# A change to a kernel

A Trainium2 kernel in raw Bass. Each change is traced through the code before it is run; then its result is given, and at the end why.

## The inputs

From the reference program:

~~~python
D_MODEL = 2048
BATCH = 1
SEQ = 512
DEPTH = 1
N_MIXERS = 4
N_HEADS = 16
HEAD_DIM = D_MODEL // N_HEADS
MLA_HEADS = 16
MLA_Q_LORA = 512
MLA_KV_LORA = 512
MLA_NOPE = 128
MLA_ROPE = 64
MLA_V = 128
ROPE_THETA = 10000.0
HGRN_EXPAND = 128
HGRN_HEADS = D_MODEL // HGRN_EXPAND
HGRN_KDIM = HGRN_EXPAND
HGRN_VDIM = D_MODEL // HGRN_HEADS
HGRN_CHUNK = 64
Q_BLOCK = 128
MOBA_BLOCK = 256
MOBA_TOPK = 3
MOBA_Q_CHUNK = 16
D_FF = 4 * D_MODEL
ALPHA = float((2 * DEPTH) ** 0.25)
BETA = float((8 * DEPTH) ** -0.25)
LN_EPS = 1e-5
RMS_EPS = 1e-6
N_MLA_LAYERS = len(range(0, DEPTH, N_MIXERS))
N_HGRN_LAYERS = len(range(1, DEPTH, N_MIXERS))
N_SB_LAYERS = len(range(2, DEPTH, N_MIXERS))
N_MOBA_LAYERS = len(range(3, DEPTH, N_MIXERS))
kernel_name = "hybrid_mla_hgrn2_stickbreak_moba_deepnorm"
F32 = jnp.float32
_drawn_inputs = setup_inputs
def setup_inputs(seed: int = 0) -> dict:
    key = jax.random.key(seed)
    ks = jax.random.split(key, 20)
    def dense(k, shape, fan_in, scale=1.0):
        return jax.random.normal(k, shape, F32) * (scale * fan_in ** -0.5)
    def gain(k, shape):
        return 1.0 + 0.05 * jax.random.normal(k, shape, F32)
    D = D_MODEL
    mla_in_w = MLA_Q_LORA + MLA_KV_LORA + MLA_ROPE
    return {
        "x": jax.random.normal(ks[0], (BATCH, SEQ, D), F32),
        "mla_w_in": dense(ks[1], (N_MLA_LAYERS, D, mla_in_w), D),
        "mla_q_norm": gain(ks[2], (N_MLA_LAYERS, MLA_Q_LORA)),
        "mla_kv_norm": gain(ks[3], (N_MLA_LAYERS, MLA_KV_LORA)),
        "mla_w_uq": dense(ks[4], (N_MLA_LAYERS, MLA_Q_LORA, MLA_HEADS * (MLA_NOPE + MLA_ROPE)), MLA_Q_LORA),
        "mla_w_ukv": dense(ks[5], (N_MLA_LAYERS, MLA_KV_LORA, MLA_HEADS * (MLA_NOPE + MLA_V)), MLA_KV_LORA),
        "mla_w_o": dense(ks[6], (N_MLA_LAYERS, MLA_HEADS * MLA_V, D), MLA_HEADS * MLA_V, BETA),
        "hgrn_w_in": dense(ks[7], (N_HGRN_LAYERS, D, 4 * D), D),
        "hgrn_lb_logits": 0.1 * jax.random.normal(ks[8], (DEPTH, D), F32),
        "hgrn_o_norm": gain(ks[9], (N_HGRN_LAYERS, D)),
        "hgrn_w_o": dense(ks[10], (N_HGRN_LAYERS, D, D), D, BETA),
        "sb_w_in": dense(ks[11], (N_SB_LAYERS, D, 3 * D), D),
        "sb_w_o": dense(ks[12], (N_SB_LAYERS, D, D), D, BETA),
        "moba_w_in": dense(ks[13], (N_MOBA_LAYERS, D, 3 * D), D),
        "moba_w_o": dense(ks[14], (N_MOBA_LAYERS, D, D), D, BETA),
        "ln_g": gain(ks[15], (DEPTH, 2, D)),
        "ln_b": 0.02 * jax.random.normal(ks[16], (DEPTH, 2, D), F32),
        "mlp_w1": dense(ks[17], (DEPTH, D, D_FF), D),
        "mlp_w2": dense(ks[18], (DEPTH, D_FF, D), D_FF, BETA),
    }
def setup_inputs(seed=0):
    import zlib
    import numpy as np
    out = dict(_drawn_inputs(seed))
    spreads = {}
    factors = {'mla_q_norm': 8.0, 'mla_kv_norm': 8.0}
    for name, (base, spread) in spreads.items():
        noise = np.random.default_rng([zlib.crc32(name.encode()), seed]).standard_normal(out[name].shape)
        drawn = base * np.exp(spread * noise) if base else spread * noise
        out[name] = __import__('jax').numpy.asarray(drawn.astype(out[name].dtype))
    for name, factor in factors.items():
        out[name] = (out[name] * factor).astype(out[name].dtype)
    return out
~~~

## The kernel

This version passes the check below. Parts that the changes do not touch are left out, as marked.

~~~python
import concourse.bass as bass
from concourse import mybir
from contextlib import ExitStack
P = 128
D = 2048
S = 512
KD = D // P
TT = S // P
LORA = 512
KL = LORA // P
HEADS = 16
PAIRS = HEADS // 2
NOPE, ROPE, VDIM = 128, 64, 128
# ... lines 14 to 19 left out
HB = 1024
IN_TILES = 2 * KL + 1
IN_HB = 2 * IN_TILES
QKV_HB = 4
HB_QKV = IN_HB
HB_O = HB_QKV + QKV_HB * PAIRS
O_HB = CG * KD // 2
# ... lines 27 to 32 stand in the diff
SCORE_COLS = 1280
A22, A11, A12, S1, S2, S3, S4 = range(7)
STEP_OF = (A11, A12, S2, S1, S3, S4, A22)
STEPS = 7
# ... lines 37 to 39 left out
HK = KD // 2
# ... lines 41 to 52 left out
LAST_UP_OF_SLOT = tuple(max(u for u in range(STEPS) if UP_SLOT[u] == s) for s in range(SLOTS))
RESIDUAL_FROM = 3
LAST_ORDER = (0, 1, 2, 3, 5, 4, 6)
PIECE = 512
KB = 1024
PLAIN = 2
# ... lines 59 to 71 left out
def mla_mlp_program(nc, xT, x, w, w_up, w_down, const, gain, ln, out):
    f32, f32r = mybir.dt.float32, mybir.dt.float32r
    ALU, ACT, AX = mybir.AluOpType, mybir.ActivationFunctionType, mybir.AxisListType
    with ExitStack() as ctx:
        arena = ctx.enter_context(nc.sbuf_tensor("arena", [P, 53200], f32))
        base = nc.sbuf_base - 53200 * 4
        place = [base]
        def sb(name, shape, dt=f32, at=None):
            size = 4
            for n in shape[1:]:
                size *= n
            if at is None:
                at = place[0]
                place[0] += size
            assert at + size <= base + 53200 * 4, name
            return nc.alloc_sbuf_tensor_at(name, shape, dt, offset=at)
        def sem(name):
            return ctx.enter_context(nc.semaphore(name))
        act_hi, act_lo = sb("act_hi", [P, KD, S], f32r), sb("act_lo", [P, KD, S], f32r)
        mid_hi, mid_lo = sb("mid_hi", [P, 8, S], f32r), sb("mid_lo", [P, 8, S], f32r)
        overlay = place[0]
        assert overlay == base + 96 * KB
        probs = sb("probs", [P, 2, SCORE_COLS])
        pt_hi = sb("pt_hi", [P, 2, SCORE_COLS], f32r)
        pt_lo = sb("pt_lo", [P, 2, SCORE_COLS], f32r)
        load_area = place[0]
        k_hi, k_lo = sb("k_hi", [P, 2, S], f32r), sb("k_lo", [P, 2, S], f32r)
        qr = sb("qr", [P, 2, S], f32r)
        halves = (slice(0, 64), slice(64, 128))
        kr_hi, kr_lo = sb("kr_hi", [P, S], f32r), sb("kr_lo", [P, 2, S], f32r)
        place[0] += 2 * KB
        v_hi, v_lo = sb("v_hi", [P, TT, 2 * VDIM], f32r), sb("v_lo", [P, TT, 2 * VDIM], f32r)
        rot, swap = sb("rot", [P, S]), sb("swap", [P, S])
        rope_table = sb("rope_table", [P, 2 * S])
        rope_cos, rope_sin = rope_table[:, 0:S], rope_table[:, S:2 * S]
        assert place[0] <= base + 164 * KB
        q_hi, q_lo = act_hi[:, HEADS - 2:HEADS, :], act_lo[:, HEADS - 2:HEADS, :]
        x_raw = sb("x_raw", [P, KD, S], at=load_area)
# ... lines 110 to 115 stand in the diff
        table = sb("table", [P, 2 * P])
        ident = table[:, 0:P]
        mask = table[:, P:2 * P]
        ident_r, mask_r = sb("ident_r", [P, P], f32r), sb("mask_r", [P, P], f32r)
        ones = sb("ones", [P, P])
        gains = sb("gains", [P, 8 + 2 * KD])
        small = sb("small", [P, 160])
# ... lines 123 to 131 left out
        rows = sb("rows", [P, TT, D], at=base + 80 * KB)
        up_act = [None] * STEPS
        for step, left in enumerate(STEP_OF):
            up_act[left] = tuple(sb(f"up_{part}{left}", [P, HK, HT], f32r, at=base + (UP_ACT_AT[step] + 8 * i) * KB)
                                 for i, part in enumerate(("hi", "lo")))
        a21 = up_act[S3]
        norm_t = sb("norm_t", [P, KD, 2, HT], at=base + 112 * KB)
        sum_1 = sb("sum_1", [P, HK, HT], at=base + 80 * KB)
        sum_2 = sb("sum_2", [P, HK, HT], at=base + 88 * KB)
        b12, t3, b22_0, b11_0, b21_0, b22_1 = (sb(f"up_{name}", [P, HB], at=base + (148 + 4 * i) * KB)
                                               for i, name in enumerate(("b12", "t3", "b22_0", "b11_0", "b21_0", "b22_1")))
        b11_1, b21_1 = (sb(f"up_{name}_1", [P, HB], at=base + (134 + 4 * i) * KB) for i, name in enumerate(("b11", "b21")))
        b11, b21, b22 = (b11_0, b11_1), (b21_0, b21_1), (b22_0, b22_1)
        hidden = sb("hidden", [P, 8, HT], at=base + 112 * KB)
        h_hi, h_lo = (sb(f"h_{part}", [P, STEPS, HT], f32r, at=base + (120 + 7 * i) * KB)
                      for i, part in enumerate(("hi", "lo")))
        kept = sb("kept", [P, 3, HT], at=base + 144 * KB)
        acc = sb("acc", [P, TT, D], at=base + 80 * KB)
        down_act = [sb(f"down_act{s}", [P, 2, CK, HT], f32r, at=base + DOWN_ACT_AT[s] * KB) for s in range(STEPS)]
        residual = sb("residual", [P, 2, D // 2], at=base + 112 * KB)
        ln_rows = [sb(f"ln_rows{i}", [P, D], at=base + (8, 120)[i] * KB) for i in range(2)]
        d_b12, d_b11, d_b22_0 = (sb(f"d_{name}", [P, 2, HB], at=base + (148 + 8 * i) * KB)
                                 for i, name in enumerate(("b12", "b11", "b22_0")))
        d_b21 = sb("d_b21", [P, 2, HB], at=base + 134 * KB)
        d_t3, d_b22_1 = sb("d_t3", [P, 2, HB], at=base + 56 * KB), sb("d_b22_1", [P, 2, HB], at=base)
        d_b22 = (d_b22_0, d_b22_1)
        rows_kept = nc.dram_tensor("rows_kept", (TT, P, D), f32).ap()
        acts_kept = nc.dram_tensor("acts_kept", (DOWN_CHUNKS, STEPS, P, 2, CK, HT), f32).ap()
# ... lines 160 to 166 stand in the diff
        raw_loaded = [sem(f"raw_loaded{i}") for i in range(RAWS)]
        w_hi_made, w_split, w_used = sem("w_hi_made"), sem("w_split"), sem("w_used")
        x_hi_made, x_split = sem("x_hi_made"), sem("x_split")
        consts_made = sem("consts_made")
        in_done, latent_kept, squared = sem("in_done"), sem("latent_kept"), sem("squared")
        ssq_done, var_made, root_made, dve_chain = sem("ssq_done"), sem("var_made"), sem("root_made"), sem("dve_chain")
        diag_made, inv_spread = sem("diag_made"), sem("inv_spread")
        latent_scaled, latent_hi, latent_split = sem("latent_scaled"), sem("latent_hi"), sem("latent_split")
        rope_done, rope_swapped, rope_cosined = sem("rope_done"), sem("rope_swapped"), sem("rope_cosined")
        rope_sined, rope_rotated, rope_hi, rope_split = sem("rope_sined"), sem("rope_rotated"), sem("rope_hi"), sem("rope_split")
        zeroed = sem("zeroed")
# ... lines 178 to 193 left out
        b11_loaded, b21_loaded, b22_loaded = ([sem(f"{name}_loaded{i}") for i in range(2)] for name in ("b11", "b21", "b22"))
# ... lines 195 to 205 left out
        residual_gained, residual_biased, residual_added = sem("residual_gained"), sem("residual_biased"), sem("residual_added")
        first_gains_loaded, last_gains_loaded = sem("first_gains_loaded"), sem("last_gains_loaded")
        block = ctx.enter_context(nc.Block())
        @block.sync
# ... lines 210 to 222 stand in the diff
                      .then_inc(raw_loaded[s], 16)
            def load_up(buffer, i, role, loaded):
                sp.dma_start(buffer[:, :], w_up[4 * i + role]).then_inc(loaded, 16)
# ... lines 226 to 242 left out
            sp.wait_ge(w_split, N_HB)
# ... lines 244 to 351 left out
            def store_piece(t, i):
                cols = slice(PIECE * i, PIECE * i + PIECE)
                sp.dma_start(out[t][:, cols], acc[:, t, cols]).then_inc(stored[t], 16)
# ... lines 355 to 362 left out
                sp.wait_ge(stored[t], 16 * CG)
        @block.gpsimd
        def _(pool):
            def rest(turn, s):
# ... lines 367 to 373 stand in the diff
                rest(N_HB // SLOTS, s)
            for g in range(2):
                part = slice(4 * g, 4 * g + 4)
                pool.wait_ge(up_act_hi, 3 + g)
                pool.tensor_tensor(up_act[A12][1][:, part, :], norm_t[:, HK + 4 * g:HK + 4 * g + 4, 0, :],
                                   up_act[A12][0][:, part, :].bitcast(f32), ALU.subtract).then_inc(up_act_lo_pool, 1)
            def residual_part(r, h):
                first = D // 2 * (r % 2) + PIECE * h
                return residual[:, r % 2, PIECE * h:PIECE * h + PIECE], slice(first, first + PIECE)
            def beside_evictions(q, i):
                if i == 0:
                    pool.wait_ge(down_lo_b, STEPS * q + 3)
                elif i == 1:
                    pool.wait_ge(down_t_made, 8 * q + 8)
                elif i == 2:
# ... lines 389 to 391 left out
            def gain_residual(q, r, h):
                part, cols = residual_part(r, h)
# ... lines 394 to 397 left out
                pool.tensor_tensor(part, part, ln_rows[0][:, cols], ALU.mult).then_inc(residual_gained, 1)
            def bias_residual(q, r, h):
                part, cols = residual_part(r, h)
                pool.wait_ge(residual_gained, 2 * r + h + 1)
                beside_evictions(q, 2 * h + 1)
                pool.tensor_tensor(part, part, ln_rows[1][:, cols], ALU.add).then_inc(residual_biased, 1)
# ... lines 404 to 410 left out
            for t in range(TT):
                for i in range(CG if t < TT - 1 else 2):
                    part = slice(PIECE * i, PIECE * i + PIECE)
                    pool.wait_ge(gained, CG * t + i + 1)
                    pool.tensor_tensor(acc[:, t, part], acc[:, t, part], ln_rows[1][:, part], ALU.add).then_inc(out_made[t], 1)
        @block.scalar
# ... lines 417 to 439 stand in the diff
                if j == KL:
                    act.wait_ge(ssq_done, 1)
                act.activation(latent[:, j, :], bank[:, j % 2, :], ACT.Copy)
                act.activation(square[:, j % KL, :], bank[:, j % 2, :], ACT.Square).then_inc(latent_kept, 1)
                weights(2 * j + SLOTS + 1)
            def root_of(n, cols=slice(0, TT)):
                act.wait_ge(var_made, n + 1)
                act.activation(root[:, cols], ssq[:, cols], ACT.Sqrt).then_inc(root_made, 1)
            def latent_his(g):
                for j in range(KL * g, KL * g + KL):
                    act.wait_ge(latent_scaled, j + 1)
                    act.activation(mid_hi[:, j, :], latent[:, j, :], ACT.Copy).then_inc(latent_hi, 1)
            def rope_swap(r):
# ... lines 453 to 455 left out
                for q in range(4):
                    last = act.activation(swap[32 * q:32 * q + 32, :],
                                          bank[32 * (q ^ 1):32 * (q ^ 1) + 32, 0 if r is KEY else 6, :], ACT.Copy)
# ... lines 459 to 469 left out
            weights(HB_QKV + 2)
            latent_his(1)
            rope_swap(KEY)
            weights(HB_QKV + 3)
            def key_rope_hi():
                act.wait_ge(rope_rotated, 1)
                act.activation(kr_hi[:, :], rot[:, :], ACT.Copy).then_inc(rope_hi, 1)
            def proj_copy(pair, m, dst, b):
                act.wait_ge(proj_done, 6 * pair + m + 1)
                act.activation(dst, bank[:, b, :], ACT.Copy).then_inc(proj_hi, 1)
            def query(pair, h):
                proj_copy(pair, h, q_hi[:, h, :], 6 + h)
            def rope_query(pair):
                weights(HB_QKV + QKV_HB, pair)
                rope_swap(pair + 1)
            def rope_query_hi(pair):
                act.wait_ge(rope_rotated, pair + 2)
                for half, h in zip(halves, range(2)):
                    last = act.activation(qr[half, h, :], rot[half, :], ACT.Copy)
                last.then_inc(rope_hi, 1)
            def key(pair, h):
                if h:
                    weights(HB_QKV + QKV_HB + 1, pair)
                proj_copy(pair, 2 + h, k_hi[:, h, :], 7 - h)
                if h:
                    weights(HB_QKV + QKV_HB + 2, pair)
            def values(pair):
                for i in range(2):
                    proj_copy(pair, 4 + i, v_hi[:, 2 * i:2 * i + 2, :], 7 - i)
                weights(HB_QKV + QKV_HB + 3, pair)
# ... lines 500 to 506 left out
            def prob_t_his(pair, h):
                act.wait_ge(transposed, 2 * pair + h + 1)
                for a, b in ((0, 512), (512, SCORE_COLS)):
                    act.activation(pt_hi[:, h, a:b], score_bank(h)[:, a:b], ACT.Copy).then_inc(pt_hi_made, 1)
            def head_out_hi(pair, h):
                act.wait_ge(pv_done, 2 * pair + h + 1)
                act.activation(act_hi[:, bass.ds(2 * pair + h, 1), :].rearrange("p o s -> p (o s)"), bank[:, 3 * h, :],
                               ACT.Copy).then_inc(o_hi_made, 1)
# ... lines 515 to 541 left out
            with act.Fori(0, PAIRS - 1) as pair:
# ... lines 543 to 547 left out
            with act.Fori(0, O_HB // SLOTS - 1) as turn:
                for s in range(SLOTS):
                    weights(HB_O + SLOTS + s, turn)
            def affine(n):
                a, g = n // HK, n % HK
                act.wait_ge(t_done, n + 1)
                for k in (2 * g, 2 * g + 1):
                    last = act.activation(norm_t[:, k, a, :], bank[:, 4 + n % 4, HT * (k % 2):HT * (k % 2) + HT], ACT.Identity,
                                          scale=gains[:, 8 + k:9 + k], bias=gains[:, 8 + KD + k:9 + KD + k])
                last.then_inc(t_act, 1)
            def act_his(left, source, first, g):
                part = slice(4 * g, 4 * g + 4)
                act.activation(up_act[left][0][:, part, :], source[:, first + 4 * g:first + 4 * g + 4, :], ACT.Copy)\
                    .then_inc(up_act_hi, 1)
            def plain_weights(i, n):
                loaded = (b11_loaded[0], b12_loaded, b21_loaded[0], b22_loaded[i])[n]
                act.wait_ge(loaded, 16 * (i + 1) if n != B22 else 16)
                if i == 0:
                    act.wait_ge(w_used, N_HB - 3 + n)
# ... lines 567 to 569 left out
                act.activation(w_hi[:, PLAIN_SLOT[n], :], source[:, :], ACT.Copy).then_inc(up_hi, 1)
            def up_weights(i, u, source):
# ... lines 572 to 575 left out
                act.activation(w_hi[:, UP_SLOT[u], :], source[:, :], ACT.Copy).then_inc(up_hi, 1)
# ... lines 577 to 589 left out
            def keep_product(i, n, of, after):
                act.wait_ge(up_unit, up_steps(i, after - 1))
                act.activation(kept[:, n, :], of[:, 0:HT], ACT.Copy).then_inc(p_kept, 1)
# ... lines 593 to 602 left out
            def hidden_hi(i):
# ... lines 604 to 606 left out
                act.activation(h_hi[:, :, :], hidden[:, 1:8, :], ACT.Copy).then_inc(h_hi_made, 1)
# ... lines 608 to 640 left out
            def split_sums(left, source, first, made):
                for g in range(2):
                    act.wait_ge(sum_made, made + g + 1)
                    act_his(left, source, first, g)
# ... lines 645 to 693 left out
            for t in range(2):
                root_of(2 + t, slice(t, t + 1))
# ... lines 696 to 700 left out
            root_of(4, slice(2, 3))
# ... lines 702 to 704 left out
            act.wait_ge(w_used, N_HB - SLOTS)
            for g in range(2):
                act_his(A12, norm_t[:, :, 0, :], HK, g)
            root_of(5, slice(3, 4))
# ... lines 709 to 713 left out
            for g in range(2):
                act.wait_ge(t_act, HK // 2 + g + 1)
                act.wait_ge(t_dve, HK // 2 + g + 1)
                act.activation(a21[0][:, 4 * g:4 * g + 4, :], norm_t[:, 4 * g:4 * g + 4, 1, :], ACT.Copy).then_inc(up_act_hi, 1)
# ... lines 718 to 723 left out
            def spread_ln(row, part, b):
                act.activation(bank[:, b, :], ln_rows[row][:, PIECE * part:PIECE * part + PIECE], ACT.Copy)\
                    .then_inc(ln_spread, 1)
            def down_weights(q, n):
# ... lines 728 to 742 left out
                act.activation(w_hi[:, DOWN_SLOT[n], :], source[:, ab, :], ACT.Copy).then_inc(down_hi, 1)
# ... lines 744 to 771 left out
            root_of(6, slice(0, 2))
# ... lines 773 to 778 left out
            for t in range(2, TT):
                root_of(5 + t, slice(t, t + 1))
# ... lines 781 to 783 left out
        def _(dve):
# ... lines 785 to 789 left out
            def inv_root(n, src, scale, eps, cols=slice(0, TT)):
                ssq, root, inv, tmp, rstd = (v[:, cols] for v in all_roots)
# ... lines 792 to 798 left out
            def inv_root_of_row(n, t):
                ssq, root, inv, tmp, rstd = (v[:, t:t + 1] for v in all_roots)
                dve.tensor_scalar(ssq, moments[:, t, 1:2], 1.0, LN_EPS, ALU.mult, ALU.add).then_inc(var_made, 1)
                dve.wait_ge(root_made, n + 1)
                link(dve.reciprocal(inv, root))
                link(dve.tensor_scalar(tmp, inv, inv, ssq, ALU.mult, ALU.mult))
                link(dve.tensor_scalar(tmp, tmp, -0.5, 1.5, ALU.mult, ALU.add))
# ... lines 806 to 812 stand in the diff
            dve.wait_ge(x_split, KD)
            for h in range(2):
                last = dve.memset(kr_lo[64 - 64 * h:128 - 64 * h, h, :].bitcast(f32), 0.0)
            last.then_inc(zeroed, 1)
# ... lines 817 to 828 left out
            def latent_los(g):
                for j in range(KL * g, KL * g + KL):
                    dve.wait_ge(latent_hi, j + 1)
                    dve.tensor_tensor(mid_lo[:, j, :], latent[:, j, :], mid_hi[:, j, :].bitcast(f32), ALU.subtract)\
# ... lines 833 to 849 left out
            def key_rope_lo():
                dve.wait_ge(rope_hi, 1)
                dve.wait_ge(zeroed, 1)
                for half, h in zip(halves, range(2)):
                    last = dve.tensor_tensor(kr_lo[half, h, :], rot[half, :], kr_hi[half, :].bitcast(f32), ALU.subtract)
                last.then_inc(rope_split, 1)
            def proj_rest(pair, m, lo, hi, b):
                dve.wait_ge(proj_hi, 6 * pair + m + 1)
                dve.tensor_tensor(lo, bank[:, b, :], hi.bitcast(f32), ALU.subtract).then_inc(proj_split, 1)
# ... lines 859 to 862 left out
            def rope_query_lo(pair):
                dve.wait_ge(rope_hi, pair + 2)
                for half, other, h in zip(halves, halves[::-1], range(2)):
                    last = dve.tensor_tensor(qr[other, h, :], rot[half, :], qr[half, h, :].bitcast(f32), ALU.subtract)
# ... lines 867 to 869 left out
            def values(pair):
                for i in range(2):
                    part = slice(2 * i, 2 * i + 2)
# ... lines 873 to 891 left out
            def prob_t_los(pair, h):
                for i, (a, b) in enumerate(((0, 512), (512, SCORE_COLS))):
                    dve.wait_ge(pt_hi_made, 4 * pair + 2 * h + i + 1)
                    dve.tensor_tensor(pt_lo[:, h, a:b], score_bank(h)[:, a:b], pt_hi[:, h, a:b].bitcast(f32),
                                      ALU.subtract).then_inc(pt_split, 1)
            def head_out_lo(pair, h):
                dve.wait_ge(o_hi_made, 2 * pair + h + 1)
                head = bass.ds(2 * pair + h, 1)
                dve.tensor_tensor(act_lo[:, head, :].rearrange("p o s -> p (o s)"), bank[:, 3 * h, :],
                                  act_hi[:, head, :].rearrange("p o s -> p (o s)").bitcast(f32), ALU.subtract)\
# ... lines 902 to 932 left out
            with dve.Fori(0, PAIRS - 1) as pair:
# ... lines 934 to 957 left out
            def affine(n):
                a, g = n // HK, n % HK
                dve.wait_ge(t_done, n + 1)
                for k in (2 * g, 2 * g + 1):
                    last = dve.tensor_scalar(norm_t[:, k, a, :], bank[:, 4 + n % 4, HT * (k % 2):HT * (k % 2) + HT],
                                             gains[:, 8 + k:9 + k], gains[:, 8 + KD + k:9 + KD + k], ALU.mult, ALU.add)
                last.then_inc(t_dve, 1)
            def left_lo(parts, source, first, count):
                for g in range(2):
                    part = slice(4 * g, 4 * g + 4)
                    dve.wait_ge(up_act_hi, count + g + 1)
                    dve.tensor_tensor(parts[1][:, part, :], source[:, first + 4 * g:first + 4 * g + 4, :],
                                      parts[0][:, part, :].bitcast(f32), ALU.subtract).then_inc(up_act_lo, 1)
            def up_rest(i, u):
# ... lines 972 to 974 left out
                dve.tensor_tensor(w_lo[:, s, :], source[:, :], w_hi[:, s, :].bitcast(f32), ALU.subtract).then_inc(up_lo, 1)
            def plain_rest(i, n):
                s, source = PLAIN_SLOT[n], (b11[0], b12, b21[0], b22[i])[n]
                dve.wait_ge(up_hi, 4 * i + n + 1)
                dve.tensor_tensor(w_lo[:, s, :], source[:, :], w_hi[:, s, :].bitcast(f32), ALU.subtract).then_inc(up_lo, 1)
            def b11_ready(i):
                dve.wait_ge(b11_loaded[i % 2], 16 * (i // 2 + (2 if i % 2 == 0 else 0)))
            def up_t3(i):
# ... lines 983 to 986 left out
                dve.tensor_tensor(t3[:, :], b22[i % 2][:, :], b12[:, :], ALU.subtract).then_inc(up_t_made, 1)
            def up_t1(i):
                b11_ready(i)
                dve.wait_ge(up_t_made, 4 * (i - PLAIN) + 1)
                dve.tensor_tensor(b12[:, :], b12[:, :], b11[i % 2][:, :], ALU.subtract).then_inc(up_t_made, 1)
# ... lines 992 to 995 left out
            def up_t4(i):
                dve.wait_ge(up_lo, up_parts(i, 1))
                dve.wait_ge(up_t_made, 4 * (i - PLAIN) + 3)
                dve.tensor_tensor(b21[i % 2][:, :], b21[i % 2][:, :], b11[i % 2][:, :], ALU.subtract).then_inc(up_t_made, 1)
# ... lines 1000 to 1004 left out
            def hidden_sums(i):
                dve.wait_ge(h_made, i + 1)
                dve.tensor_tensor(hidden[:, 4, :], hidden[:, 0, :], hidden[:, 1, :], ALU.add).then_inc(h_sums, 1)
                dve.tensor_tensor(hidden[:, 6, :], hidden[:, 2, :], hidden[:, 0, :], ALU.subtract).then_inc(h_sums, 1)
                dve.wait_ge(h_sums, 4 * i + 1)
                dve.tensor_tensor(hidden[:, 5, :], hidden[:, 4, :], hidden[:, 2, :], ALU.subtract).then_inc(h_sums, 1)
                dve.wait_ge(h_sums, 4 * i + 3)
                dve.tensor_tensor(hidden[:, 7, :], hidden[:, 3, :], hidden[:, 5, :], ALU.subtract).then_inc(h_sums, 1)
# ... lines 1013 to 1069 left out
            def down_rest(q, pos):
                s = step_at(q, pos)
                source = (d_b11, d_b21, d_b11, d_b12, d_t3, d_b22[q % 2], d_b21)[s]
                for ab, made in enumerate((down_lo, down_lo_b)):
                    n = 2 * pos + ab
                    dve.wait_ge(down_hi, UNITS * q + n + 1)
                    dve.tensor_tensor(w_lo[:, DOWN_SLOT[n], :], source[:, ab, :], w_hi[:, DOWN_SLOT[n], :].bitcast(f32),
                                      ALU.subtract).then_inc(made, 1)
# ... lines 1078 to 1134 left out
            def measure_rows(first, col):
                for t in range(2):
                    measure(first + t, col)
# ... lines 1138 to 1195 left out
            def lo_last(ab):
                n, made = 12 + ab, (down_lo, down_lo_b)[ab]
                dve.wait_ge(down_hi, UNITS * (PERIODS - 1) + n + 1)
                dve.tensor_tensor(w_lo[:, DOWN_SLOT[n], :], d_b21[:, ab, :], w_hi[:, DOWN_SLOT[n], :].bitcast(f32),
                                  ALU.subtract).then_inc(made, 1)
            def first_rows():
                two = slice(0, 2)
# ... lines 1203 to 1301 left out
        def _(pe):
            read_out = [0]
            def weights_read():
                read_out[0] += 1
            def product(out_, a_hi, a_lo, b_hi, b_lo, start, stop, more=False):
                first_pass = pe.matmul(out_, a_hi, b_hi, start=start, stop=False, skip_group_check=more)
                if read_out[0]:
                    first_pass.then_inc(w_used, read_out[0])
                    read_out[0] = 0
                pe.matmul(out_, a_hi, b_lo, start=False, stop=False, skip_group_check=more)
                return pe.matmul(out_, a_lo, b_hi, start=False, stop=stop, skip_group_check=more)
            def stream_tile(n, slot, dst, ready=None):
                for half in range(2):
                    s = (slot + half) % SLOTS
                    pe.wait_ge(w_split, n + half + 1)
                    for kk in range(KD // 2):
                        k = half * KD // 2 + kk
                        if ready:
                            ready(k)
                        cols = slice(P * kk, P * kk + P)
                        last = product(dst, w_hi[:, s, cols], w_lo[:, s, cols], act_hi[:, k, :], act_lo[:, k, :],
                                       k == 0, k == KD - 1)
                    weights_read()
                return last
            def in_tile(j, b, ready=None):
                if j >= 2:
                    pe.wait_ge(latent_kept, j - 1)
                return stream_tile(2 * j, 2 * b, bank[:, b, :], ready)
            def sum_squares(g):
                pe.wait_ge(latent_kept, KL * g + KL)
                for t in range(TT):
                    for j in range(KL):
                        last = pe.matmul(bank[:, 2, TT * g + t:TT * g + t + 1], square[:, j, P * t:P * t + P], ones[:, 0:1],
                                         start=j == 0, stop=j == KL - 1)
                last.then_inc(ssq_done, 1)
            def spread_inverse(g):
                pe.wait_ge(diag_made, g + 1)
                if g:
                    pe.wait_ge(latent_scaled, KL)
# ... lines 1341 to 1352 stand in the diff
            def first_squares_midway(k):
                if k == 5:
                    sum_squares(0)
            in_tile(5, 1, first_squares_midway).then_inc(in_done, 1)
            in_tile(6, 0).then_inc(in_done, 1)
            spread_inverse(0)
            in_tile(7, 1).then_inc(in_done, 1)
# ... lines 1360 to 1365 left out
            stream_tile(16, 0, bank[:, 0, :], squares_midway).then_inc(rope_done, 1)
            def head_tile(pair, hb, at, lat, dst, width=P):
                s = (HB_QKV + hb) % SLOTS
                pe.wait_ge(w_split, HB_QKV + QKV_HB * pair + hb + 1)
                for k in range(KL):
                    cols = slice(at + width * k, at + width * k + P)
                    last = product(dst, w_hi[:, s, cols], w_lo[:, s, cols], mid_hi[:, lat + k, :], mid_lo[:, lat + k, :],
                                   k == 0, k == KL - 1)
                return last
            def first(pair):
                return isinstance(pair, int) and pair == 0
            def query(pair, h):
                if first(pair):
# ... lines 1379 to 1383 left out
                if h:
                    weights_read()
            def rope_query(pair):
                pe.wait_ge(proj_split, 6 * pair + 1)
                head_tile(pair, 1, 0, 0, bank[:, 6, :]).then_inc(rope_done, 1)
                weights_read()
            def key(pair, h):
                if h == 0:
                    if first(pair):
# ... lines 1393 to 1397 left out
                if h:
                    weights_read()
            def value(pair, i):
                s = (HB_QKV + 3) % SLOTS
                pe.wait_ge(w_split, HB_QKV + QKV_HB * pair + 4)
                pe.wait_ge(proj_split, 6 * pair + 3 + i)
                for half in range(2):
                    tok = slice(P * (2 * i + half), P * (2 * i + half) + P)
                    for k in range(KL):
                        cols = slice(2 * VDIM * k, 2 * VDIM * k + 2 * VDIM)
                        last = product(bank[:, 7 - i, 256 * half:256 * half + 256], mid_hi[:, KL + k, tok],
                                       mid_lo[:, KL + k, tok], w_hi[:, s, cols], w_lo[:, s, cols], k == 0, k == KL - 1)
                last.then_inc(proj_done, 1)
                if i:
                    weights_read()
            def scores(pair, h):
# ... lines 1414 to 1416 left out
                if not first(pair):
                    pe.wait_ge(o_split, 2 * pair + h - 1)
                for t in range(TT):
                    q, keys = slice(P * t, P * t + P), slice(0, P * (t + 1))
                    dst = score_bank(h)[:, SCORE_AT[t]:SCORE_AT[t] + P * (t + 1)]
                    product(dst, q_hi[:, h, q], q_lo[:, h, q], k_hi[:, h, keys], k_lo[:, h, keys], True, False)
# ... lines 1423 to 1434 left out
            def weigh_values(pair, h):
# ... lines 1436 to 1438 left out
                for k in range(TT):
                    at, n = PROB_T_AT[k], S - P * k
                    v = slice(VDIM * h, VDIM * h + VDIM)
                    last = product(bank[:, 3 * h, P * k:S], v_hi[:, k, v], v_lo[:, k, v], pt_hi[:, h, at:at + n],
                                   pt_lo[:, h, at:at + n], k == 0, k == TT - 1)
                last.then_inc(pv_done, 1)
            def row_part(cg, parity, m, t):
                s = (HB_O + m) % SLOTS
# ... lines 1447 to 1449 left out
                for kk in range(2):
                    k = 2 * m + kk
                    tok = slice(P * t, P * t + P)
                    cols = slice(512 * kk, 512 * kk + 512)
                    last = product(dst, act_hi[:, k, tok], act_lo[:, k, tok], w_hi[:, s, cols], w_lo[:, s, cols],
                                   k == 0, k == KD - 1)
                if m == KD // 2 - 1:
                    last.then_inc(block_done, 1)
            def first_row_parts():
                pe.wait_ge(proj_split, 6 * PAIRS)
                for m in range(EARLY):
                    pe.wait_ge(w_split, HB_O + m + 1)
# ... lines 1462 to 1491 left out
            with pe.Fori(1, PAIRS - 1) as pair:
                attention(pair, True)
            attention(PAIRS - 1, False)
            def row_block(cg, m, n):
                pe.wait_ge(w_split, n + 1)
                for t in range(2 if cg == 0 and m < EARLY else TT):
                    row_part(cg, cg % 2, m, t)
                weights_read()
            def transpose_rows(n, tiles=range(2), ends=True):
# ... lines 1501 to 1506 left out
                elif a and g == 0:
# ... lines 1508 to 1510 left out
                for kk in range(2):
                    k = 2 * g + kk
                    for t in tiles:
                        last = pe.transpose(bank[:, 4 + n % 4, HT * kk + P * t:HT * kk + P * t + P],
# ... lines 1515 to 1517 left out
            for cg in range(CG):
                for m in range(KD // 2 - (SLOTS if cg == CG - 1 else 0)):
                    if cg == 0 and m == KD // 2 - 1:
                        pe.wait_ge(o_split, HEADS)
                    row_block(cg, m, HB_O + KD // 2 * cg + m)
            for t in range(TT):
# ... lines 1524 to 1526 left out
                for i in range(SLOTS):
                    if t == 0:
                        pe.wait_ge(w_split, N_HB - SLOTS + i + 1)
                    row_part(CG - 1, 1, KD // 2 - SLOTS + i, t)
                    if t == TT - 1:
                        weights_read()
            def up_products(u, parity, ready=None):
# ... lines 1534 to 1536 left out
                for k in range(HK):
                    if ready and k % 4 == 0:
                        pe.wait_ge(ready[0], ready[1] + k // 4 + 1)
                    cols = slice(P * k, P * k + P)
                    last = product(dst, w_hi[:, s, cols], w_lo[:, s, cols], a_hi[:, k, :], a_lo[:, k, :],
                                   u in (0, 1, 3) and k == 0, k == HK - 1, u in (2, 4, 5, 6))
                last.then_inc(up_unit, 1)
            def plain_step(i, u, ready=None):
# ... lines 1545 to 1547 left out
                for k in range(HK):
                    if ready and k % 4 == 0:
                        pe.wait_ge(ready[0], ready[1] + k // 4 + 1)
                    cols = slice(P * k, P * k + P)
                    last = product(bank[:, b, 0:HT], w_hi[:, s, cols], w_lo[:, s, cols], a_hi[:, k, :], a_lo[:, k, :],
# ... lines 1553 to 1584 left out
            def up_pair(i, parity):
                first = isinstance(i, int) and i == PLAIN
                second = isinstance(i, int) and i == PLAIN + 1
# ... lines 1588 to 1625 left out
            def down_part_products(s, n, parity, t):
# ... lines 1627 to 1629 left out
                for kk in range(2):
                    k, tok, cols = 2 * ab + kk, slice(P * t, P * t + P), slice(512 * kk, 512 * kk + 512)
# ... lines 1632 to 1634 left out
            def down_period(q, parity, c, end=False):
                first = isinstance(q, int) and q == 0
                second = isinstance(q, int) and q == 1
# ... lines 1638 to 1737 left out
~~~

## The check

Each version is built for the chip and then run in the instruction-level simulator with its race detector on. The run must end, and the outputs must be finite and agree with the reference within bounds. A version can fail by a data race, a semaphore race, a deadlock, NaN or inf, wrong values, a read of memory that it has not written, or a refusal by the build. The simulator fills memory that was never written with NaN and refuses most reads of bytes that still belong to an earlier tile.

## Change 1, to the kernel above

~~~diff
--- before.py
+++ after.py
@@ -27,6 +27,9 @@
 N_HB = HB_O + O_HB
 SLOTS = 4
 RAWS = 2
+FIRST_COLS = 2 * P
+FIRST_X = 4
+WARM = 10
 EARLY = 2
 SCORE_AT = {0: 0, 2: 128, 3: 512, 1: 1024}
 PROB_T_AT = {0: 0, 1: 512, 3: 896, 2: 1024}
@@ -110,6 +113,7 @@
         latent = sb("latent", [P, 2 * KL, S], at=overlay)
         square = sb("square", [P, KL, S], at=overlay + 4 * 2 * KL * S)
         diag = sb("diag", [P, TT, P], at=overlay + 4 * 3 * KL * S)
+        first_raw = sb("first_raw", [P, SLOTS, HB], at=base + 64 * KB)
         raw = sb("raw", [P, RAWS, HB], at=base + 164 * KB)
         place[0] = base + 172 * KB
         w_hi, w_lo = sb("w_hi", [P, SLOTS, HB], f32r), sb("w_lo", [P, SLOTS, HB], f32r)
@@ -160,7 +164,10 @@
         bank = ctx.enter_context(nc.psum_tensor("bank", [P, 8, 512], f32))
         def score_bank(h):
             return bank[:, 3 * h:3 * h + 3, :].rearrange("p b n -> p (b n)")
+        x_tile_loaded = [sem(f"x_tile_loaded{k}") for k in range(FIRST_X)]
         x_loaded = [sem(f"x_loaded{i}") for i in range(KD // 2)]
+        first_loaded, second_loaded = ([sem(f"{name}_loaded{j}") for j in range(n)] for name, n in (("first", 2), ("second", SLOTS)))
+        first_hi, first_lo = sem("first_hi"), sem("first_lo")
         table_loaded, gains_loaded = sem("table_loaded"), sem("gains_loaded")
         rows_loaded = [sem(f"rows_loaded{t}") for t in range(TT)]
         stored = [sem(f"stored{t}") for t in range(TT)]
@@ -210,13 +217,32 @@
         def _(sp):
             def load_x(i):
                 sp.dma_start(x_raw[:, 2 * i:2 * i + 2, :], xT[:, 2 * i:2 * i + 2, :]).then_inc(x_loaded[i], 16)
-            sp.dma_start(raw[:, 0, :], w[0]).then_inc(raw_loaded[0], 16)
-            load_x(0)
-            load_x(1)
-            sp.dma_start(raw[:, 1, :], w[1]).then_inc(raw_loaded[1], 16)
-            for i in range(2, KD // 2):
+            def load_x_tile(k):
+                sp.dma_start(x_raw[:, k, :], xT[:, k, :]).then_inc(x_tile_loaded[k], 16)
+            def load_first(j):
+                sp.dma_start(first_raw[:, j, 0:FIRST_COLS], w[2 * j, :, 0:FIRST_COLS]).then_inc(first_loaded[j], 16)
+            def load_rest(j):
+                sp.dma_start(first_raw[:, j, FIRST_COLS:HB], w[2 * j, :, FIRST_COLS:HB]).then_inc(second_loaded[j], 16)
+            def load_second(j):
+                sp.dma_start(first_raw[:, 2 + j, :], w[2 * j + 1]).then_inc(second_loaded[2 + j], 16)
+            load_first(0)
+            load_x_tile(0)
+            load_first(1)
+            load_x_tile(1)
+            load_rest(0)
+            load_x_tile(2)
+            load_rest(1)
+            load_x_tile(3)
+            load_x(2)
+            load_x(3)
+            load_second(0)
+            load_x(4)
+            load_second(1)
+            for i in range(5, KD // 2):
                 load_x(i)
-            with sp.Fori(1, N_HB // RAWS) as i:
+            for s in range(RAWS):
+                sp.dma_start(raw[:, s, :], w[SLOTS + s]).then_inc(raw_loaded[s], 16)
+            with sp.Fori(SLOTS // RAWS + 1, N_HB // RAWS) as i:
                 for s in range(RAWS):
                     sp.wait_ge(w_split, RAWS * i + s - RAWS + 1)
                     sp.dma_start(raw[:, s, :], w[bass.ds(RAWS * i + s, 1)].rearrange("o p n -> (o p) n"))\
@@ -367,7 +393,8 @@
                 pool.wait_ge(w_hi_made, SLOTS * turn + s + 1)
                 pool.tensor_tensor(w_lo[:, s, :], raw[:, s % RAWS, :], w_hi[:, s, :].bitcast(f32), ALU.subtract)\
                     .then_inc(w_split, 1)
-            with pool.Fori(0, N_HB // SLOTS) as turn:
+            pool.wait_ge(w_split, SLOTS)
+            with pool.Fori(1, N_HB // SLOTS) as turn:
                 for s in range(SLOTS):
                     rest(turn, s)
             for s in range(N_HB % SLOTS):
@@ -417,23 +444,29 @@
         def _(act):
             def weights(n, turns=0):
                 s = n % SLOTS
-                act.wait_ge(raw_loaded[s % RAWS], 16 * (SLOTS // RAWS * turns + n // RAWS + 1))
-                if n >= SLOTS:
-                    act.wait_ge(w_used, SLOTS * turns + n - SLOTS + 1)
+                act.wait_ge(raw_loaded[s % RAWS], 16 * (SLOTS // RAWS * turns + n // RAWS - SLOTS // RAWS + 1))
+                act.wait_ge(w_used, SLOTS * turns + n - SLOTS + 1)
                 act.activation(w_hi[:, s, :], raw[:, s % RAWS, :], ACT.Copy).then_inc(w_hi_made, 1)
+            def first_weights(j):
+                act.wait_ge(first_loaded[j], 16)
+                act.activation(w_hi[:, j, 0:FIRST_COLS], first_raw[:, j, 0:FIRST_COLS], ACT.Copy).then_inc(first_hi, 1)
+            def second_weights(s):
+                act.wait_ge(second_loaded[s], 16)
+                cols = slice(FIRST_COLS if s < 2 else 0, HB)
+                act.activation(w_hi[:, s, cols], first_raw[:, s, cols], ACT.Copy).then_inc(w_hi_made, 1)
             for k in range(KD):
-                if k in (0, 3):
-                    weights(k // 3)
-                act.wait_ge(x_loaded[k // 2], 16)
+                if k < 2:
+                    first_weights(k)
+                if k in (2, 3, 8, 10):
+                    second_weights((2, 3, 8, 10).index(k))
+                act.wait_ge(x_tile_loaded[k] if k < FIRST_X else x_loaded[k // 2], 16)
                 act.activation(act_hi[:, k, :], x_raw[:, k, :], ACT.Copy).then_inc(x_hi_made, 1)
-            weights(2)
             act.dma_start(table[:, :], const[:, 0:2 * P]).then_inc(table_loaded, 16)
             act.dma_start(rope_table[:, :], const[:, 2 * P:2 * P + 2 * S]).then_inc(table_loaded, 16)
             act.dma_start(gains[:, :], gain).then_inc(gains_loaded, 16)
             act.wait_ge(table_loaded, 32)
             act.activation(ident_r[:, :], ident, ACT.Copy)
             act.activation(mask_r[:, :], mask, ACT.Copy).then_inc(consts_made, 1)
-            weights(3)
             def keep_latent(j):
                 weights(2 * j + SLOTS)
                 act.wait_ge(in_done, j + 1)
@@ -806,7 +839,20 @@
                 link(dve.tensor_scalar(rstd, inv, tmp, None, ALU.mult))
                 dve.tensor_scalar(nmr[:, t:t + 1], moments[:, t, 0:1], rstd, -1.0, ALU.mult, ALU.mult).then_inc(row_scaled, 1)
             dve.memset(ones[:, :], 1.0).then_inc(consts_made, 1)
+            def first_weights(j):
+                dve.wait_ge(first_hi, j + 1)
+                dve.tensor_tensor(w_lo[:, j, 0:FIRST_COLS], first_raw[:, j, 0:FIRST_COLS], w_hi[:, j, 0:FIRST_COLS].bitcast(f32),
+                                  ALU.subtract).then_inc(first_lo, 1)
+            def second_weights(s):
+                dve.wait_ge(w_hi_made, s + 1)
+                cols = slice(FIRST_COLS if s < 2 else 0, HB)
+                dve.tensor_tensor(w_lo[:, s, cols], first_raw[:, s, cols], w_hi[:, s, cols].bitcast(f32), ALU.subtract)\
+                   .then_inc(w_split, 1)
             for k in range(KD):
+                if k < 2:
+                    first_weights(k)
+                if k in (2, 3, 8, 10):
+                    second_weights((2, 3, 8, 10).index(k))
                 dve.wait_ge(x_hi_made, k + 1)
                 dve.tensor_tensor(act_lo[:, k, :], x_raw[:, k, :], act_hi[:, k, :].bitcast(f32), ALU.subtract)\
                    .then_inc(x_split, 1)
@@ -1341,12 +1387,34 @@
                 for t in range(TT):
                     last = pe.matmul(bank[:, 3, P * t:P * t + P], ones[:, :], diag[:, t, :], start=True, stop=True)
                 last.then_inc(inv_spread, 1)
+            def first_product(j, k):
+                if k < 2:
+                    pe.wait_ge(first_lo, j + 1)
+                elif k == 2 or k == KD // 2:
+                    pe.wait_ge(w_split, j + (1 if k == 2 else 3))
+                pe.wait_ge(x_split, k + 1)
+                s, kk = j + 2 * (k // (KD // 2)), k % (KD // 2)
+                cols = slice(P * kk, P * kk + P)
+                return product(bank[:, j, :], w_hi[:, s, cols], w_lo[:, s, cols], act_hi[:, k, :], act_lo[:, k, :],
+                               k == 0, k == KD - 1)
+            pe.wait_ge(consts_made, 1)
+            for i in range(WARM):
+                pe.matmul(bank[:, 7, 0:P], ones[:, :], ones[:, :], start=True, stop=True)
+            for g in range(KD // 4):
+                for j in range(2):
+                    for k in range(2 * g, 2 * g + 2):
+                        last = first_product(j, k)
+                    if g == KD // 4 - 1:
+                        weights_read()
+            for g in range(KD // 4, KD // 2 - 2):
+                for j in range(2):
+                    for k in range(2 * g, 2 * g + 2):
+                        last = first_product(j, k)
             for j in range(2):
-                def x_ready(k, j=j):
-                    if j == 0:
-                        pe.wait_ge(x_split, k + 1)
-                last = stream_tile(2 * j, 2 * j, bank[:, j, :], x_ready)
+                for k in range(KD - 4, KD):
+                    last = first_product(j, k)
                 last.then_inc(in_done, 1)
+                weights_read()
             for j in range(2, 5):
                 in_tile(j, j % 2).then_inc(in_done, 1)
             pe.wait_ge(consts_made, 2)
~~~

### Trace

1. Hunks in order.
 - Constants `FIRST_COLS = 256`, `FIRST_X = 4`, `WARM = 10`.
 - `first_raw`, [P, 4, 1024] fp32, placed at base + 64 KB.
 - New semaphores `x_tile_loaded[4]`, `first_loaded[2]`, `second_loaded[4]`, `first_hi`, `first_lo`.
 - SP: w[0..3] go to `first_raw`, x tiles 0 to 3 load singly, `raw` starts at w[4], and the loop starts at 3.
 - Pool: waits for `w_split` 4 and loops from turn 1.
 - Act: new wait formula in `weights`; `first_weights` and `second_weights` interleaved with x; `weights(2)` and `weights(3)` removed.
 - DVE: makes the lo parts of w blocks 0 to 3.
 - PE: waits `consts_made` 1, runs ten warm matmuls into bank 7, then products for tiles 0 and 1 interleaved in banks 0 and 1.

2. Space. `act_hi` takes 16·512·4 = 32 KB (0–32), `act_lo` 32–64, `mid_hi` 64–80, `mid_lo` 80–96. `first_raw` is 16 KB at 64–80, exactly `mid_hi`. Could `mid_hi` be written while `first_raw` is still read? Its first writer is `latent_his`, on Act behind `act.wait_ge(latent_scaled, j + 1)`. That follows the norm of the latents, which needs `in_done` from tiles whose products waited for `w_split` 4. Those increments come from DVE's last reads of `first_raw`, and Act's own reads precede `w_hi_made` 4, which DVE awaited. Closed. `x_raw` begins at 96 + 30 = 126 KB and ends at 158 KB, clear of `rope_table` at 158–162.

3. Loads. `first_raw[j]` gets w[2j] in columns 0:256 (`first_loaded[j]`) and 256:1024 (`second_loaded[j]`); `first_raw[2+j]` gets w[2j+1]. Each semaphore has one DMA, so a wait for 16 is a full landing. `raw[s]` gets w[4+s] without a wait; nothing used `raw` before. N_HB = 18 + 32 + 32 = 82, so the loop runs i = 3..40 (the bound is exclusive, as in the attention loops). At i = 3, s = 0 block 6 waits `w_split` ≥ 5, the split of block 4, the previous occupant. At i = 40, s = 1 block 81 waits for 80, the split of block 79. Both are right.

4. Counts in `weights`. Block n is load (n−4)//2 + 1 on its `raw_loaded`. The formula gives 16·(n//2 − 2 + 1): n = 4 → 16, n = 6 → 32. For n = HB_O+4 = 54 at turn 0 it gives 16·26, and block 54 is load 26. Good. The printed calls start at `weights(2*j + SLOTS)` = 4, so `w_used` ≥ 1 is the smallest wait.

5. Two engines now increment `w_split`. DVE makes 1 to 4 and Pool the rest. Can Pool's increment meet a wait meant for DVE? `pool.wait_ge(w_split, SLOTS)` stands before Pool's first increment, so values 1 to 4 come from DVE only. Pool's first trip waits `w_hi_made` 5, made by `weights(4)` after Act's four from `second_weights`. Closed.

6. Act and DVE order. Act at k = 0, 1 does first parts, then at k = 2, 3, 8, 10 second parts 0 to 3. DVE follows the same order, waiting `first_hi` j+1 and `w_hi_made` s+1. Neither waits on PE here, so this stretch cannot cycle.

7. PE products. Slot is j + 2·(k//8): tile 0 uses slots 0 and 2 (w[0], w[1]), tile 1 uses 1 and 3 (w[2], w[3]). For k = 0, 1 only columns 0:256 are read, behind `first_lo` j+1. At k = 2 the wait is `w_split` j+1, at k = 8 it is j+3. `x_split` k+1 covers x. The groups run k = 0..7, 8..11, 12..15 per tile, each k once. Start is at k = 0 in separate banks, so one start does not clear the other group's bits; the Trainium skill's PSUM page confines the clearing to the output's bank.

8. `w_used`. After tile 0's k = 7 the count goes on tile 1's k = 6 matmul, value 1 (slot 0). After tile 1's k = 7 it goes on tile 0's k = 8, value 2 (slot 1). Value 3 goes on tile 1's k = 12 after tile 0 ends (slot 2). Value 4 goes on the first matmul of `in_tile(2)` (slot 3). `weights(4..7)` wait 1..4 for slots 0..3. `in_tile(2)` needs `latent_kept` 1 and `w_split` 5; `keep_latent(0)` runs `weights(4)` on `w_used` 1 and needs `in_done` 1, both already issued without it. No deadlock.

9. Warm matmuls. `pe.wait_ge(consts_made, 1)` comes before reads of `ones`. Who can raise `consts_made`? DVE: `dve.memset(ones[:, :], 1.0).then_inc(consts_made, 1)`. Act: `act.activation(mask_r[:, :], mask, ACT.Copy).then_inc(consts_made, 1)`. The total is 2, and the later wait, `pe.wait_ge(consts_made, 2)`, needs both.
 Is Act's increment ordered after DVE's? Act's waits before it are `first_loaded`, `second_loaded`, `x_tile_loaded`, `x_loaded` and `table_loaded`, all raised by DMAs. None comes from DVE. SP's loads ahead of these wait for nothing either.
 So on a schedule where DVE is late, all of Act's copies and its `mask_r` increment can come first. The value 1 then releases PE while `ones` is unwritten. PE has no earlier wait on DVE; `first_lo` comes only after the warm loop.
 The increment that meets the wait is therefore not determined: a wait for 1 on a semaphore with two unordered incrementers.

10. Would timing hide it? DVE's memset is an early instruction and Act's increment comes after sixteen x copies and three more DMAs, so the actual values would be right. A checker of ordering looks at permitted schedules, and nothing else orders the pair.

11. Remaining places. Warm writes bank 7 with `start=True`, fp32, 128 columns: legal. Bank 7's later users start their own groups after PE work in queue order. Whether an omitted line waits on `x_loaded[0]` or `x_loaded[1]`, now never raised, cannot be seen.

12. Weighing. Layout, slot numbers, `w_used`, `raw_loaded` and the `w_split` handover all close. What stays open is `pe.wait_ge(consts_made, 1)`, which either DVE's or Act's increment can meet, at PE's first instruction. The unwritten read of `ones` is only a consequence on an unlikely schedule. The forecast is a semaphore race; the remaining doubt is whether the detector accepts the observed order.

Verdict before the run: it fails with a semaphore race (chance of passing: 22 in 100).

### Result

The version failed with a semaphore race.

~~~text
SemaphoreRace: Activation (I-1014) increments semaphore 137:consts_made from 1 to 2 and is not ordered after PE (I-6903)'s wait for it >= 1, which can be met by DVE (I-3405) (incremented it to 1) and also by this update: on hardware the wait may pass after either.
~~~

## Trying a fix

Step 9 found it: I-6903 is the new `pe.wait_ge(consts_made, 1)`, I-3405 the `ones` memset, I-1014 the `mask_r` copy. Here Act's update is to follow DVE's. A wait on Act supplies that and keeps the total of 2 for any other readers. The `w_split` handover already has one.

~~~diff
--- before.py
+++ after.py
@@ -467,4 +467,5 @@
             act.wait_ge(table_loaded, 32)
             act.activation(ident_r[:, :], ident, ACT.Copy)
+            act.wait_ge(consts_made, 1)
             act.activation(mask_r[:, :], mask, ACT.Copy).then_inc(consts_made, 1)
             def keep_latent(j):
~~~

Act's increment now follows a wait that only DVE's increment can meet, so PE's wait for 1 always means that `ones` is written, and the wait for 2 still needs both. The memset depends on nothing printed from Act, so no cycle appears. The space and the counts stay unchanged. The remaining risk is a second fault hidden behind the first, such as a left-out wait on `x_loaded[0]`; the printed handovers all close, so passing is likely. Chance of passing: 86 in 100.

The patched version passed the check.

The run confirms the cause: with Act's update behind DVE's, the detector accepts PE's wait for 1; the patched version was not run on a chip. The patch cures the fault and keeps the whole change. It gives up a little independence: the `mask_r` copy, and what follows it on Act, now waits for the `ones` memset, which its data do not need. The printed code shows no other place to mend.

## Why change 1 failed

For a wait for at least a count, an increment that it did not count but that could meet the wait in place of a counted one is safe only when it is ordered after the wait or after the increments that were counted. The message applies this rule. Before the change the printed PE wait was for 2, the sum of both increments, so their order did not matter.

On a chip the early order (not run) would let the warm matmuls read stale `ones`, but they write bank 7, whose printed later users begin with a start matmul that overwrites. `sum_squares` stayed behind the wait for 2. By the printed code, only the checker objects.

The trace in hindsight. Step 9 decided it and holds. The result settles step 12's doubt whether the detector would accept the observed order: it refused, although DVE had incremented first. The patched version keeps the load, slot and `w_used` changes, so step 11's open question about an omitted wait on `x_loaded[0]` or `x_loaded[1]`, which rested on left-out lines, turned up no fault in the simulator.

To carry over. When a change adds an earlier, lower wait on a semaphore that more than one instruction or DMA raises, list every incrementer and check that each increment beyond the waited value is ordered after the wait or after the increments that the wait counts. A total that is safe at its full count is not thereby safe at a partial one.
